# A change to a kernel

A Trainium2 kernel in raw Bass. Each change is traced through the code before it is run; then its result is given, and at the end why.

## The inputs

From the reference program:

~~~python
D_MODEL = 1024
BATCH = 1
SEQ = 128
DEPTH = 1
DEC_BATCH = 1
DEC_SEQ = 512
PAST_LEN = 256
GRID_W = 64
N_HEADS = 8
HEAD_DIM = 64
V_HEAD_DIM = 2 * HEAD_DIM
Q_WIDTH = N_HEADS * 2 * HEAD_DIM
ATTN_WIDTH = N_HEADS * V_HEAD_DIM
ROPE_AXIS_DIM = HEAD_DIM // 2
ROPE_BASE = 10000.0
Q_BLOCK = 128
CHUNK = 128
GMLP_WIDTH = D_MODEL
N_GMLP_GROUPS = 8
GMLP_GROUP_DIM = GMLP_WIDTH // N_GMLP_GROUPS
N_EXPERTS = 16
EC_CAPACITY_FACTOR = 2
D_EXPERT = 2048
IN_WIDTH = 2 * Q_WIDTH + ATTN_WIDTH + 2 * GMLP_WIDTH + 2 * D_MODEL
EPS = 1e-6
kernel_name = "hybrid_diffattn_gmlp_ecmoe_prefix_step"
_drawn_inputs = setup_inputs
def setup_inputs(seed: int = 0) -> dict:
    key = jax.random.key(seed)
    ks = jax.random.split(key, 32)
    f32 = jnp.float32
    nrm = lambda k, shape, s: jax.random.normal(k, shape, f32) * s
    D = D_MODEL
    return {
        'x_prompt': nrm(ks[0], (BATCH, SEQ, D), 1.0),
        'x_sample': nrm(ks[1], (DEC_BATCH, DEC_SEQ, D), 1.0),
        'cache_k': nrm(ks[2], (DEC_BATCH, DEPTH, PAST_LEN, N_HEADS, 2, HEAD_DIM), 1.0),
        'cache_v': nrm(ks[3], (DEC_BATCH, DEPTH, PAST_LEN, N_HEADS, V_HEAD_DIM), 1.0),
        'c': nrm(ks[4], (DEC_BATCH, D), 1.0),
        'c_ctx': nrm(ks[5], (D,), 1.0),
        'w_ada': nrm(ks[6], (DEPTH, D, 6 * D), D ** -0.5),
        'b_ada': nrm(ks[7], (DEPTH, 6 * D), 0.02),
        'norm1_g': 1.0 + nrm(ks[8], (DEPTH, D), 0.02),
        'norm2_g': 1.0 + nrm(ks[9], (DEPTH, D), 0.02),
        'w_in': nrm(ks[10], (DEPTH, D, IN_WIDTH), D ** -0.5),
        'q_norm_g': 1.0 + nrm(ks[11], (DEPTH, HEAD_DIM), 0.02),
        'k_norm_g': 1.0 + nrm(ks[12], (DEPTH, HEAD_DIM), 0.02),
        'lambda_q1': nrm(ks[13], (DEPTH, HEAD_DIM), 0.1),
        'lambda_k1': nrm(ks[14], (DEPTH, HEAD_DIM), 0.1),
        'lambda_q2': nrm(ks[15], (DEPTH, HEAD_DIM), 0.1),
        'lambda_k2': nrm(ks[16], (DEPTH, HEAD_DIM), 0.1),
        'subln_g': 1.0 + nrm(ks[17], (DEPTH, V_HEAD_DIM), 0.02),
        'gmlp_ln_g': 1.0 + nrm(ks[18], (DEPTH, GMLP_WIDTH), 0.02),
        'gmlp_ln_b': nrm(ks[19], (DEPTH, GMLP_WIDTH), 0.02),
        'w_spatial': nrm(ks[20], (DEPTH, N_GMLP_GROUPS, CHUNK, CHUNK), CHUNK ** -0.5),
        'b_spatial': 1.0 + nrm(ks[21], (DEPTH, N_GMLP_GROUPS, CHUNK), 0.02),
        'w_out': nrm(ks[22], (DEPTH, D, D), D ** -0.5),
        'w_router': nrm(ks[23], (DEPTH, D, N_EXPERTS), D ** -0.5),
        'w_gate_e': nrm(ks[24], (DEPTH, N_EXPERTS, D, D_EXPERT), D ** -0.5),
        'w_up_e': nrm(ks[25], (DEPTH, N_EXPERTS, D, D_EXPERT), D ** -0.5),
        'w_down_e': nrm(ks[26], (DEPTH, N_EXPERTS, D_EXPERT, D), D_EXPERT ** -0.5),
    }
def setup_inputs(seed=0):
    import zlib
    import numpy as np
    out = dict(_drawn_inputs(seed))
    spreads = {}
    factors = {'norm1_g': 3.367,
     'norm2_g': 2.952,
     'q_norm_g': 8.0,
     'k_norm_g': 3.112,
     'lambda_q1': 4.781,
     'lambda_k1': 5.044,
     'lambda_q2': 4.768,
     'lambda_k2': 4.994,
     'subln_g': 3.882,
     'gmlp_ln_g': 5.567,
     'gmlp_ln_b': 5.296,
     'b_spatial': 4.607}
    for name, (base, spread) in spreads.items():
        noise = np.random.default_rng([zlib.crc32(name.encode()), seed]).standard_normal(out[name].shape)
        drawn = base * np.exp(spread * noise) if base else spread * noise
        out[name] = __import__('jax').numpy.asarray(drawn.astype(out[name].dtype))
    for name, factor in factors.items():
        out[name] = (out[name] * factor).astype(out[name].dtype)
    return out
~~~

## The kernel

This version passes the check below. Parts that the changes do not touch are left out, as marked.

~~~python
from contextlib import ExitStack
import numpy as np
import concourse.bass as bass
from concourse import mybir
F32 = mybir.dt.float32
F32R = mybir.dt.float32r
U32 = mybir.dt.uint32
ALU = mybir.AluOpType
ACT = mybir.ActivationFunctionType
AX = mybir.AxisListType
P = 128
D = 1024
KT = D // P
LAT = 512
CTX = 128
NL = LAT // P
NT = NL + CTX // P
TOK = LAT + CTX
PAST = 256
NPAST = PAST // P
H = 8
HD = 64
VD = 128
G = 8
E = 16
FE = 2048
CAP_L = 2 * LAT // E
CAP_C = 2 * CTX // E
CAP = CAP_L + CAP_C
# ... lines 30 to 32 left out
CW = 512
# ... lines 34 to 37 left out
NR = 6
NP = 3
NSPLIT = 4
BLOCKS = ([("ada", a) for a in range(4)]
# ... lines 42 to 48 left out
EC = 24
# ... lines 50 to 52 left out
FIRST_B = BLOCKS.index(("gb", 0))
RAW_SLOT = [n % NRAW if n < 2 * FIRST_B else n % 2 for n in range(PRE)]
EXPERT_SLOT = [2, 0, 1] + list(range(NRAW, NRAWE))
RAW_BEFORE = [RAW_SLOT.count(s) for s in range(NRAWE)]
def raw_before(n):
    before = [m for m in range(n) if RAW_SLOT[m] == RAW_SLOT[n]]
# ... lines 59 to 64 left out
SPLIT = [n for n in range(PRE) if BLOCKS[n // 2][0] != "ada"]
SPLIT_AT = {n: i for i, n in enumerate(SPLIT)}
# ... lines 67 to 70 left out
def split_before(n):
    before = [m for m in SPLIT[:SPLIT_AT[n]] if split_slot(m) == split_slot(n)]
# ... lines 73 to 89 left out
STAGED = [(b, t) for b, (kind, _) in enumerate(BLOCKS) if kind in ("v", "zu") for t in range(NT)]
STAGE_AT = {s: n for n, s in enumerate(STAGED)}
NSTAGE = 3
# ... lines 93 to 97 left out
def multiplied(n):
    return sum(1 for m in range(n + 1) if stores_of(m) == 0)
NU = H * NT
def unit_keys(u):
    return (0, NPAST + NL) if u % NT < NL else (NPAST + NL, 1)
GROUPS_QK = 3
HALVES = 2 * NT
# ... lines 105 to 110 left out
def unit_groups(u):
    h, t = u // NT, u % NT
    own = groups_a(u - 2) if u >= 2 else []
    qk = [group_qk(h + 1, t - 1)] if 1 <= t <= GROUPS_QK and h + 1 < H else []
    return own, qk
TRANSPOSED = [group_qk(0, g) for g in range(GROUPS_QK)]
# ... lines 117 to 119 left out
GROUP_AT = {g[:3]: n for n, g in enumerate(TRANSPOSED)}
# ... lines 121 to 127 left out
def in_tail(n):
    return TRANSPOSED[n][0] == "a" and TRANSPOSED[n][1] >= NU - 3
def weigh_bank(u):
    return 7 if u >= NU - 3 and u % 2 == 1 else 5
def head_bank(n):
    if n < GROUPS_QK or in_tail(n) and TRANSPOSED[n][2]:
        return 6
    return 4 if TRANSPOSED[n][0] == "a" else 6 + (gates_of(QK_UNIT[of_kind(n, "qk")]) + 1) % 2
SG_STEP = {4 * fb + 2: fb for fb in range(4)}
HID_STEP = {4 * fb + 4: fb for fb in range(4)}
HT_STEP = {4 * fb + 5: fb for fb in range(4)}
HTO_STEP = {4 * fb + 6: fb for fb in range(4)}
YE_STEP = 20
XT_STEP = {17: 0, 18: 1}
XM_STEP = {18: 0, 19: 1}
XH_STEP = {19: 0, 20: 1}
XL_STEP = {21: 0, 22: 1}
AHEAD = NSPLIT - 1
ORDER = [NL] + list(range(NL))
# ... lines 147 to 173 stand in the diff
    if step[0] in "WX":
        return [step]
    return [(step[0], step[1], i) for i in range({"C": 1, "T": 2, "L": 1, "A": 1, "J": 1, "F": 1}.get(step[0], 0))]
P2 = [p for step in STEPS for p in pieces_of(step)]
def emptied_piece2(n):
    act = P2[n][0] == "X"
    return "act" if act else "dve", sum(1 for p in P2[:n + 1] if (p[0] == "X") == act)
def constants():
    half = HD // 4
# ... lines 183 to 185 left out
    ang = np.concatenate([row, row, col, col], axis=-1).astype(np.float32)
    sign = np.repeat(np.array([-1, 1, -1, 1], np.float32), half)
    cos = np.ones((TOK, HD), np.float32)
    sin = np.zeros((TOK, HD), np.float32)
# ... lines 190 to 200 left out
def trunk_program(nc, A, O_y, O_ys, O_k, O_v):
# ... lines 202 to 240 left out
    def place(name, shape, dt=F32, offset=None):
        size = 4 * int(np.prod(shape[1:]))
        o = at[0] if offset is None else offset
        assert o + size <= end, (name, o + size - end)
        if offset is None:
            at[0] += (size + 31) // 32 * 32
        return nc.alloc_sbuf_tensor_at(name, list(shape), dt, offset=o)
# ... lines 248 to 256 left out
    mcol = place("mcol", [P, 4, KT, 2])
    amp1 = place("amp1", [P, KT, 2])
    amp2 = place("amp2", [P, KT, 2])
    var = place("var", [P, 40])
    root = place("root", [P, 40])
    rstd = place("rstd", [P, 40])
    newton = place("newton", [P, 40])
    lam = place("lam", [P, 8])
    w_r = place("w_r", [P, KT, E])
    g_sub = place("g_sub", [P, VD])
    KEEP = at[0]
# ... lines 268 to 279 left out
    WORK = at[0]
# ... lines 281 to 295 left out
    v_h1 = place("v_h1", [P, NPAST + NT, P])
# ... lines 297 to 302 left out
    at[0] = base + 2 * SLOT
    qT_hi = place("qT_hi", [P, 2, TOK], F32R)
    qT_lo0 = place("qT_lo0", [P, TOK], F32R)
    assert at[0] <= base + NRAW * SLOT
    qT_lo = [qT_lo0, qT_lo1]
    gate_s = place("gate_s", [P, NT, CW], offset=WORK - 4 * NT * CW)
    at[0] = KEEP
    kT_hi = place("kT_hi", [P, 2, PAST + TOK], F32R)
    kT_lo = place("kT_lo", [P, 2, PAST + TOK], F32R)
# ... lines 312 to 317 stand in the diff
    rst = place("rst", [P, NT, 4])
    assert at[0] <= WORK
    at[0] = WORK + 4 * NT * D
    o_t = place("o_t", [P, NT, D])
    q_h = place("q_h", [P, NT, P])
    k_h = place("k_h", [P, NPAST + NT, P])
    v_h = [place("v_h0", [P, NPAST + NT, P]), v_h1]
    m_hi = place("m_hi", [P, NT, KT, P], F32R, offset=MID)
    m_lo = place("m_lo", [P, NT, KT, P], F32R, offset=MID + 4 * KT * TOK)
    x2 = place("x2", [P, NT, D], offset=WORK)
    xw = place("xw", [P, 2 * CW], offset=WORK + 4 * NT * D)
# ... lines 329 to 339 stand in the diff
    affL = [place(f"affL{i}", [2 * E, LAT // 2]) for i in range(2)]
    affC = [place(f"affC{i}", [E, CTX]) for i in range(2)]
    others = place("others", [CAP_L, E])
    older = place("older", [CAP_L, E])
    chosen = place("chosen", [CAP_L, E])
    assert at[0] <= KEEP + 4 * (5 * NT + 2 * NPAST) * P
    at[0] = KEEP + 4 * (5 * NT + 2 * NPAST) * P + 8 * D
    gate_l = place("gate_l", [2 * E, CAP_L])
    idx_ul = place("idx_ul", [2 * E, CAP_L], U32)
    idx_fl = place("idx_fl", [2 * E, CAP_L])
    gate_r = place("gate_r", [2 * E, CAP_L])
    idx_rl = place("idx_rl", [2 * E, CAP_L])
    gate_x = place("gate_x", [E, CAP])
    idx_ux = place("idx_ux", [E, CAP_C], U32)
    idx_fx = place("idx_fx", [E, CAP])
    assert at[0] <= WORK - 512
# ... lines 356 to 379 left out
    bank_all = nc.alloc_psum_tensor("banks", [P, 8, CW], F32)
    def bank(i):
        return bank_all[:, i, :]
    with ctx:
# ... lines 384 to 389 left out
        dve_self, pool_self = sems("dve_self pool_self")
        rows_in, const_in, x_load, lam_in, wsp_in, ln_in, wr_in = sems("rows_in const_in x_load lam_in wsp_in ln_in wr_in")
        rowsT_done, cols_ready, cond_ready, lam_sums, lam_exps = sems("rowsT_done cols_ready cond_ready lam_sums lam_exps")
        var_ready, log_ready, root_done = sems("var_ready log_ready root_done")
        ssum_ready, xn_ready, h_hi_ready, h_ready = sems("ssum_ready xn_ready h_hi_ready h_ready")
        ada_done, m4_ready, conv_done, conv_ready = sems("ada_done m4_ready conv_done conv_ready")
# ... lines 396 to 401 left out
        stage_mul, zn_pre, zn_ready = sems("stage_mul zn_pre zn_ready")
# ... lines 403 to 405 left out
        tr_emptied = {"qk": sem("qk_lo"), "a": sem("aT_ready")}
        sc_done, max_done, exp_done = ([sem(f"{n}{i}") for i in range(2)] for n in ("sc_done", "max_done", "exp_done"))
# ... lines 408 to 411 left out
        p2_done, p2_emptied, p2_out_act, rstd2_ready, wrs_ready, ones_ready = sems("p2_done p2_emptied p2_out_act rstd2_ready wrs_ready ones_ready")
# ... lines 413 to 429 left out
        def wait_read(eng, n):
            b = n // 2
            kind, j = BLOCKS[b]
            if kind == "wo":
                eng.wait_ge(p2_done, P2.index(("W", ORDER[-1] if j else NT - 1, j)) + 1)
            elif b >= FIRST_B:
                eng.wait_ge(half_done, HALVES * (b - FIRST_B) + HALVES - 1 + n % 2)
            else:
                eng.wait_ge(piece_done, PIECE_AT[b, NT - 1] + 1)
        def wait_emptied(eng, step):
            who, count = emptied_piece2(P2.index(step))
            eng.wait_ge(p2_out[who], count)
        @block.sync
        def _(sp):
# ... lines 444 to 457 left out
            sp.dma_start(rows[32:40, :], A["b_spatial"].rearrange("z g p -> (z g) p")).then_inc(rows_in, 16)
            sp.dma_start(rows[40:NROWS, :], A["b_ada"].rearrange("z (k p) -> (z k) p", p=P)).then_inc(rows_in, 16)
            sp.dma_start(ident[:, :], A["ident"]).then_inc(rows_in, 16)
# ... lines 461 to 465 left out
            sp.dma_start(hilo[:, :], A["hilo"]).then_inc(const_in, 16)
            sp.dma_start(pick[:, :, :].rearrange("p a b -> p (a b)"), A["pick"]).then_inc(const_in, 16)
            sp.dma_start(b12[:, :], A["b_ada"].rearrange("z (a n) -> (z a) n", n=CW)).then_inc(const_in, 16)
            def load_qk(h):
                if h >= 1:
                    sp.wait_ge(tr_done, transposed_upto("qk", h - 1))
                c = slice(h * P, h * P + P)
                sp.dma_start(q_h[:, :, :], tiles(q_d)[:, :, c]).then_inc(qk_in, 16)
                sp.dma_start(k_h[:, 0:NPAST], ck[:, :, h, :]).then_inc(qk_in, 16)
                sp.dma_start(k_h[:, NPAST:], tiles(k_d)[:, :, c]).then_inc(qk_in, 16)
# ... lines 476 to 524 left out
            def expert_loads(e, last):
                for i in range(EC):
# ... lines 527 to 530 left out
                    src = expert_source(e, j) if j < EC else expert_source(e + 1, j - EC)
# ... lines 532 to 534 left out
                    sp.dma_start(raw_slot(slot), src).then_inc(raw_in[slot], 16)
# ... lines 536 to 540 left out
        def _(act):
            def hi(n):
                act.wait_ge(raw_in[RAW_SLOT[n]], raw_count(n))
                before = split_before(n)
                if before is not None:
                    wait_read(act, before)
# ... lines 547 to 555 left out
            def take_root(n, width, c=0):
                act.wait_ge(var_ready, n + 1)
                nc.scalar.activation(root[:, c:c + width], var[:, c:c + width], ACT.Sqrt).then_inc(root_done, 1)
            act.wait_ge(cols_ready, 1)
            nc.scalar.activation(cond[:, :, 0:2], cols[:, 0:16].rearrange("p (a k) -> p k a", k=KT), ACT.Silu).then_inc(cond_ready, 1)
            def take_ada(j):
# ... lines 562 to 564 left out
                nc.scalar.activation(m4[:, j % 2, :], bank(ADA_BANK.get(j, 6)), ACT.Copy).then_inc(m4_ready, 1)
# ... lines 566 to 573 left out
            def copy_out(want):
                while seen[0] < want:
                    n = seen[0]
                    what, which, first, k = TRANSPOSED[n]
# ... lines 578 to 589 left out
            roots = [1]
            qk_pending = []
            for b in range(FIRST_B):
# ... lines 593 to 595 left out
                if b == 4:
                    act.wait_ge(lam_sums, 1)
                    nc.scalar.activation(lam[:, 2:4], lam[:, 0:2], ACT.Exp).then_inc(lam_exps, 1)
# ... lines 599 to 605 left out
                if kind == "ada":
                    if j >= 1:
                        take_ada(j)
                    if j == 3:
                        for p in range(2 * NT):
                            act.wait_ge(piece_out_dve, p + 1)
                            src = stage[:, p % NSTAGE, :]
                            if p < KT:
                                out = h_hi[:, p, 0:LAT]
                            else:
                                k0 = 4 * (p - KT)
                                out = h_hi[:, k0:k0 + 4, LAT:TOK]
                                src = src.rearrange("p (k t) -> p k t", k=4)
                            nc.scalar.activation(out, src, ACT.Copy).then_inc(h_hi_ready, 1)
# ... lines 620 to 622 left out
                for t in range(NT):
# ... lines 624 to 642 left out
                    else:
                        s = STAGE_AT[b, t]
                        if s >= NSTAGE:
# ... lines 646 to 648 left out
                            else:
                                act.wait_ge(stage_mul, multiplied(m))
# ... lines 651 to 654 left out
                    if b == FIRST_B - 1 and 1 <= t <= GROUPS_QK:
                        copy_out(t)
            def gate(m):
                act.wait_ge(half_done, 2 * m + 2)
                if m >= NT:
                    act.wait_ge(gate_mul, m - NT + 1)
                nc.scalar.activation(gate_s[:, m % NT, :], bank(6 + m % 2), ACT.Tanh, scale=0.5).then_inc(gate_out, 1)
            def output(u):
                act.wait_ge(pv_done, u + 1)
                if u == 0:
                    act.wait_ge(root_done, roots[0])
                h, t = u // NT, u % NT
                ps, scale = bank(weigh_bank(u))[:, 0:P], rinv[:, u % NR, 0:1]
# ... lines 668 to 673 stand in the diff
            for u in range(NU):
                own, qk = unit_groups(u)
                if own:
                    copy_out(GROUP_AT[own[0][:3]] + 1)
                nk = unit_keys(u)[1] * P
                for s in range(2):
                    act.wait_ge(max_done[s], u + 1)
                    if u >= NP and s == 0:
                        act.wait_ge(tr_done, transposed_upto("a", u - NP))
                    out = (p_0, p_1)[s][:, u % NP, 0:nk]
                    nc.scalar.activation(out, bank_all[:, 2 * s:2 * s + 2, :].rearrange("p a n -> p (a n)")[:, 0:nk], ACT.Exp,
                                         bias=nbias[:, u % 2, s:s + 1], scale=HD ** -0.5,
                                         accum_out=rsum[:, u % NP, s:s + 1]).then_inc(exp_done[s], 1)
# ... lines 687 to 692 stand in the diff
                if u % HALVES == HALVES - 3:
                    hi(2 * (FIRST_B + u // HALVES + 1))
                if u % HALVES == HALVES - 2 and u + 2 < NU:
# ... lines 696 to 711 stand in the diff
            for what, t, *half in STEPS:
                if what == "T":
                    for half in range(2):
                        n = P2.index(("T", t, half))
# ... lines 716 to 723 stand in the diff
                    hi_expert(t)
                elif what == "O":
                    output(NU - 2)
                    output(NU - 1)
                elif what == "N":
                    half = half[0]
                    if half == 0:
                        act.wait_ge(x2_first, t + 1)
                    else:
# ... lines 733 to 736 left out
                elif what == "R":
                    take_rsqrt(1, t)
                elif what == "S":
# ... lines 740 to 743 left out
                    nc.scalar.activation(xn[p % 2][:, :], x2[:, t, :], ACT.Copy, scale=rstd[:, t:t + 1]).then_inc(xn2_ready, 1)
                elif what == "D":
                    act.wait_ge(p2_done, P2.index(("W", ORDER[-1], 1)) + 1)
                    for out, src in ((amp_x, amp2[:, :, :]), (shift_x, mcol[:, 2, :, :])):
                        nc.scalar.activation(out[:, :, 0:CAP_L], src[:, :, 0:1].broadcast_to([P, KT, CAP_L]), ACT.Copy).then_inc(ampx_ready, 1)
                        nc.scalar.activation(out[:, :, CAP_L:CAP], src[:, :, 1:2].broadcast_to([P, KT, CAP_C]), ACT.Copy).then_inc(ampx_ready, 1)
                elif what == "X":
                    half = half[0]
                    n = P2.index((what, t, half))
                    act.wait_ge(p2_done, n + 1)
                    if PLACE[t] >= 2 and half == 0:
                        act.wait_ge(p2_done, P2.index(("L", ORDER[PLACE[t] - 2], 0)) + 1)
# ... lines 756 to 763 left out
            wait_emptied(act, P2[-1])
# ... lines 765 to 801 left out
        def _(dve):
            chain = [0]
            def link(ins):
                chain[0] += 1
                ins.then_inc(dve_self, 1)
                dve.wait_ge(dve_self, chain[0])
            def lo(n):
                dve.wait_ge(hi_done, SPLIT_AT[n] + 1)
                slot = split_slot(n)
                nc.vector.tensor_tensor(w_lo[:, slot], raw[:, RAW_SLOT[n]], w_hi[:, slot], ALU.subtract).then_inc(lo_done, 1)
# ... lines 812 to 818 left out
            def ask_root(ins):
                ins.then_inc(var_ready, 1)
            def finish_root(width, signal=None, c=0):
                rooted[0] += 1
                dve.wait_ge(root_done, rooted[0])
# ... lines 824 to 839 left out
            dve.wait_ge(var_ready, 1)
            finish_root(NT)
            for t in range(NT):
                nc.vector.tensor_scalar(x_in[:, t, :], x_in[:, t, :], rstd[:, t:t + 1], None, ALU.mult).then_inc(xn_ready, 1)
            def conv(a):
                dve.wait_ge(conv_done, a + 1)
                if a in GATES:
# ... lines 847 to 849 left out
                    nc.vector.tensor_scalar(grow[:, g % 2, :], bank(7)[0:2, :], 0.5 if g < 2 else 1.0, None, ALU.mult).then_inc(conv_ready, 1)
                else:
                    bias = cols[:, 40 + 4 * a:44 + 4 * a].unsqueeze(2).broadcast_to([P, 4, 2])
                    nc.vector.tensor_tensor(mcol[:, VEC[a], 4 * (a % 2):4 * (a % 2) + 4, :], bank(7)[:, 0:8].rearrange("p (k c) -> p k c", c=2),
                                            bias, ALU.add).then_inc(conv_ready, 1)
                dve.wait_ge(conv_ready, a + 1)
# ... lines 856 to 866 left out
            def qk_first():
                n = pending[0]
                dve.wait_ge(piece_out_act, emptied_before(PIECE_AT[n, NT - 1] + 1, "act"))
                nc.vector.tensor_reduce(var[:, 0:8 * NT], qk_sq[:, :, :].rearrange("p t (s d) -> p (t s) d", d=HD), axis=AX.X,
                                        op=ALU.add).then_inc(sq_free, 1)
                dve.wait_ge(sq_free, i_qk[0] + 1)
                nc.vector.tensor_scalar(var[:, 0:8 * NT], var[:, 0:8 * NT], 1.0 / HD, EPS, ALU.mult, ALU.add).then_inc(var_ready, 1)
            def qk_rest():
                i = i_qk[0]
                dve.wait_ge(var_ready, rooted[0] + 1)
# ... lines 877 to 885 left out
                nc.vector.tensor_tensor(qk_raw[i % 2][:, :, :], qk_raw[i % 2][:, :, :], qk_swp[i % 2][:, :, :], ALU.add).then_inc(qk_ready, 1)
                i_qk[0] += 1
                pending.clear()
            def qk_low(n):
                what, which, first, _ = TRANSPOSED[n]
                dve.wait_ge(qk_hi, of_kind(n + 1, "qk"))
                for hi, out, src in qk_parts(which, first, bank(head_bank(n))):
                    last = nc.vector.tensor_tensor(out, src, hi, ALU.subtract)
                last.then_inc(tr_emptied["qk"], 1)
            for b in range(FIRST_B):
# ... lines 896 to 902 left out
                if kind == "ada" and b < 4:
                    if j >= 1:
                        conv(j - 1)
                    if j == 3:
# ... lines 907 to 924 left out
                        nc.vector.tensor_reduce(lam[:, 0:2], lamv[:, :, :].rearrange("p (a b) d -> p a b d", b=2)[:, :, 0, :], axis=AX.X,
                                                op=ALU.add).then_inc(lam_sums, 1)
# ... lines 927 to 946 left out
                if (kind, j) == ("v", 1):
# ... lines 948 to 950 left out
                    nc.vector.tensor_scalar(var[:, 0:NT], mv[:, :, 1], EPS, None, ALU.add).then_inc(var_ready, 1)
                    dve.wait_ge(var_ready, rooted[0] + 1)
# ... lines 953 to 957 left out
                for t in range(NT):
# ... lines 959 to 964 left out
                    if kind == "zu":
# ... lines 966 to 968 left out
                        nc.vector.tensor_tensor(w, w, stage[:, s % NSTAGE, :], ALU.mult).then_inc(stage_mul, 1)
# ... lines 970 to 975 left out
                if b == SPATIAL_AFTER:
                    for i in range(2 * NT):
# ... lines 978 to 982 left out
                        nc.vector.tensor_tensor(w, bank(n % RING).rearrange("p (g c) -> p g c", c=P), bias, ALU.add).then_inc(piece_out_dve, 1)
                    dve.wait_ge(piece_out_dve, emptied_before(PIECE_AT["sp", 2 * NT - 1] + 1, "dve"))
            amplitude(amp2, 3, 24)
            def combine(u):
                p, nk = u % NP, unit_keys(u)[1] * P
                rin = rinv[:, u % NR, :]
                dve.wait_ge(exp_done[0], u + 1)
                dve.wait_ge(exp_done[1], u + 1)
                link(nc.vector.reciprocal(rin, rsum[:, p, :]))
                link(nc.vector.scalar_tensor_tensor(out=rin[:, 1:2], in0=rsum[:, p, 0:1], scalar=lam[:, 5:6], in1=rin[:, 1:2],
                                                    op0=ALU.mult, op1=ALU.mult))
                nc.vector.scalar_tensor_tensor(out=p_0[:, p, 0:nk], in0=p_1[:, p, 0:nk], scalar=rin[:, 1:2], in1=p_0[:, p, 0:nk],
                                               op0=ALU.mult, op1=ALU.add).then_inc(a_done, 1)
            def gated(m):
                k, t = m // NT, m % NT
                dve.wait_ge(gate_out, m + 1)
                if k == 2:
                    dve.wait_ge(og_ready, 3 * NT + t + 1)
# ... lines 1001 to 1027 stand in the diff
                r, t, v = rstd[:, c:c + width], newton[:, c:c + width], var[:, c:c + width]
                link(nc.vector.tensor_tensor(t, r, r, ALU.mult))
                link(nc.vector.tensor_tensor(t, t, v, ALU.mult))
                link(nc.vector.tensor_scalar(t, t, -0.5, 1.5, ALU.mult, ALU.add))
                last = nc.vector.tensor_tensor(r, r, t, ALU.mult)
                if signal is None:
                    link(last)
# ... lines 1035 to 1053 stand in the diff
                    link(nc.vector.scalar_tensor_tensor(out=w, in0=gate_s[:, t, :], scalar=1.0, in1=w, op0=ALU.add, op1=ALU.mult))
                    for h in range(H):
                        c = slice(h * VD, (h + 1) * VD)
                        last = nc.vector.scalar_tensor_tensor(out=o_t[:, t, c], in0=o_t[:, t, c], scalar=rstd[:, t * H + h:t * H + h + 1],
# ... lines 1058 to 1082 stand in the diff
                        dve.wait_ge(mhi_ready, 2 * t + half + 1)
                        c = slice(4 * half, 4 * half + 4)
                        nc.vector.tensor_tensor(m_lo[:, t, c, :], ps.rearrange("p (k t) -> p k t", k=4), m_hi[:, t, c, :],
                                                ALU.subtract).then_inc(p2_emptied, 1)
                elif what == "W":
                    step = (what, t, *half)
                    half = half[0]
                    if t == 0 and half == 0:
                        dve.wait_ge(gate1_in, 32)
                    dve.wait_ge(x2_in[t], 16)
                    ps = piece2(step)
                    c = slice(half * CW, (half + 1) * CW)
                    s = (t + half) % 2
                    own = xw[:, s * CW:s * CW + CW]
                    nc.vector.tensor_tensor(own, ps, gate1[:, int(t == NL), c], ALU.mult).then_inc(p2_emptied, 1)
                    wait_emptied(dve, step)
                    last = nc.vector.tensor_tensor(x2[:, t, c], x2[:, t, c], own, ALU.add).then_inc((x2_first, x2_ready)[half], 1)
                elif what == "N":
                    dve.wait_ge(x2_sq, SQUARES.index((t, half[0])) + 1)
                    part = newton[:, 24 + t:25 + t]
                    if half[0] == 0:
                        link(nc.vector.tensor_scalar(part, newton[:, 8 + t:9 + t], 1.0 / D, EPS, ALU.mult, ALU.add))
                    else:
                        nc.vector.tensor_scalar(var[:, t:t + 1], newton[:, 16 + t:17 + t], 1.0 / D, part, ALU.mult, ALU.add).then_inc(var_ready, 1)
                elif what == "R":
                    finish_rsqrt(1, t, (rstd2_ready, PLACE[t] + 1))
                elif what == "L":
                    g = LG_PLACE[t]
                    nc.vector.scalar_tensor_tensor(out=lg[:, g, :], in0=piece2((what, t, 0))[:, 0:E], scalar=rstd[:, t:t + 1], in1=cst[:, int(t == NL), :],
                                                   op0=ALU.mult, op1=ALU.add).then_inc(p2_emptied, 1)
# ... lines 1113 to 1124 stand in the diff
                    else:
                        nc.vector.tensor_copy(affC[0][:, :], ps[0:E, 0:CTX]).then_inc(p2_emptied, 1)
                    wait_emptied(dve, (what, t, 0))
                elif what == "K":
                    latent = t < CAP_L // 8
                    rnd = t if latent else t - CAP_L // 8
                    rounds, aff, gates, places = (CAP_L // 8, affL, gate_l, idx_ul) if latent else (CAP_C // 8, affC, gate_x[:, CAP_L:CAP], idx_ux)
                    c = slice(8 * rnd, 8 * rnd + 8)
                    now, then = aff[rnd % 2][:, :], aff[(rnd + 1) % 2][:, :]
                    link(nc.vector.max(gates[:, c], now))
                    found = nc.vector.max_index(places[:, c], gates[:, c], now)
                    if rnd < rounds - 1:
                        link(nc.vector.match_replace(then, gates[:, c], now, -1.0))
                    elif latent:
                        nc.vector.tensor_copy(gate_r[:, :], gate_l[:, ::-1]).then_inc(top_ready, 1)
                        link(found)
                        nc.vector.tensor_copy(idx_fl[:, :], idx_ul[:, :])
                        nc.vector.tensor_copy(idx_rl[:, :], idx_ul[:, ::-1]).then_inc(top_ready, 1)
                    else:
                        link(found)
                        link(nc.vector.tensor_copy(idx_fx[:, CAP_L:CAP], idx_ux[:, :]))
                        nc.vector.tensor_scalar(idx_fx[:, CAP_L:CAP], idx_fx[:, CAP_L:CAP], float(LAT), None, ALU.add).then_inc(idx_ready, 1)
                elif what == "J" and t == 0:
# ... lines 1148 to 1152 left out
                    nc.vector.tensor_tensor(gate_c[0:CAP_L, :], gate_a, older[:, :], ALU.max).then_inc(p2_emptied, 1)
                    wait_emptied(dve, (what, t, 0))
                elif what == "J":
# ... lines 1156 to 1160 left out
                    nc.vector.tensor_copy(idx_g[0:CAP_L, :], older[:, :]).then_inc(idxg_ready, 1)
                    for i in range(2):
                        last = nc.vector.tensor_scalar(idx_l[i][:, :], older[:, :], 2.0, float(i), ALU.mult, ALU.add)
                    last.then_inc(p2_emptied, 1)
                elif what == "F":
                    ps = piece2(("F", 0, 0))
                    nc.vector.tensor_copy(idx_g[CAP_L:CAP, :], ps[CAP_L:CAP, 0:E]).then_inc(idxg_ready, 1)
                    for i in range(2):
                        nc.vector.tensor_scalar(idx_c[i][:, :], ps[0:CAP_C, E:2 * E], 2.0, float(i - 2 * LAT), ALU.mult, ALU.add)
                    nc.vector.tensor_copy(gate_c[CAP_L:CAP, :], ps[CAP_L:CAP, 2 * E:3 * E]).then_inc(p2_emptied, 1)
            wait_emptied(dve, P2[-1])
            def col(a, x):
                return a[:, x:x + 1] if isinstance(x, int) else a[:, bass.ds(x, 1)]
            def tokens_modulated(e, half):
# ... lines 1175 to 1179 left out
                nc.vector.tensor_tensor(xm[:, c], xm[:, c], shift_x[:, k, :].rearrange("p k c -> p (k c)"), ALU.add).then_inc(xs_done, 1)
# ... lines 1181 to 1233 left out
        def _(pool):
            pool.wait_ge(ada_done, 3)
            for i, name in enumerate(["lambda_q1", "lambda_k1", "lambda_q2", "lambda_k2"]):
                pool.dma_start(lamv[:, i, :], A[name].broadcast_to([P, HD])).then_inc(lam_in, 16)
            pool.dma_start(g_sub[:, :], A["subln_g"].broadcast_to([P, VD])).then_inc(lam_in, 16)
            pool.dma_start(w_sp[:, :, :], A["w_spatial"].rearrange("z g p q -> p (z g) q")).then_inc(wsp_in, 16)
            pool.wait_ge(ada_done, 6)
            for i, name in enumerate(["q_norm_g", "k_norm_g"]):
                pool.dma_start(tab[:, i, :, :, :].rearrange("p a t d -> p (a t d)"), A["rope"]).then_inc(lam_in, 16)
                pool.dma_start(gain[:, i, :], A[name].broadcast_to([P, HD])).then_inc(lam_in, 16)
            pool.dma_start(w_r[:, :, :], A["w_router"].rearrange("z (k p) e -> p (z k) e", p=P)).then_inc(wr_in, 16)
            for p in range(2 * NT):
                pool.wait_ge(h_hi_ready, p + 1)
                src = stage[:, p % NSTAGE, :]
                if p < KT:
                    h, l = h_hi[:, p, 0:LAT], h_lo[:, p, 0:LAT]
                else:
                    k0 = 4 * (p - KT)
                    h, l = h_hi[:, k0:k0 + 4, LAT:TOK], h_lo[:, k0:k0 + 4, LAT:TOK]
                    src = src.rearrange("p (k t) -> p k t", k=4)
                nc.gpsimd.tensor_tensor(l, src, h, ALU.subtract).then_inc(h_ready, 1)
            def swapped_part(i):
# ... lines 1256 to 1260 left out
                nc.gpsimd.tensor_tensor(v, v, rstd[:, 0:8 * NT].unsqueeze(2).broadcast_to([P, 8 * NT, HD]), ALU.mult).then_inc(pool_self, 1)
# ... lines 1262 to 1267 left out
            def gate_store(g):
                a = GATES[g]
                pool.wait_ge(conv_ready, a + 1)
                pool.dma_start(gate_d[:, g // 2, (g % 2) * CW:(g % 2 + 1) * CW], grow[:, g % 2, :]).then_inc(grow_out[g % 2], 16)
            def qk_store(which):
# ... lines 1273 to 1276 left out
                src = qk_raw[i % 2]
                pool.dma_start(tiles(k_d if kind == "k" else q_d)[:, :, c:c + CW], src[:, :, :]).then_inc(qk_out[i % 2], 16)
                if kind == "k":
                    pool.dma_start(out_k[:, c:c + CW], src[:, NL, :]).then_inc(qk_out[i % 2], 16)
            of_before = None
            for b in range(4, FIRST_B):
# ... lines 1283 to 1290 left out
                if BLOCKS[b - 1][0] == "ada" and BLOCKS[b - 1][1] in GATES:
                    gate_store(GATES.index(BLOCKS[b - 1][1]))
                if (kind, j) == ("zv", 0):
# ... lines 1294 to 1296 left out
                    pool.dma_start(ln_g[:, :], A["gmlp_ln_g"].broadcast_to([P, D])).then_inc(ln_in, 16)
                    pool.dma_start(ln_b[:, :], A["gmlp_ln_b"].broadcast_to([P, D])).then_inc(ln_in, 16)
                if kind == "v":
                    for t in range(NT):
                        if j == 1:
                            pool.wait_ge(zn_pre, t + 1)
                            nc.gpsimd.tensor_tensor(ob[:, t, :], ob[:, t, :], ln_b[:, :], ALU.add).then_inc(zn_ready, 1)
                        n = STAGE_AT[b, t]
                        pool.wait_ge(piece_out_act, emptied_before(PIECE_AT[b, t] + 1, "act"))
# ... lines 1306 to 1318 stand in the diff
                pool.indirect_dma_start(xg[:, :], None, xn_d, bass.IndirectOffsetOnAxis(ap=idx_g[:, e:e + 1], axis=0)).then_inc(xg_in, 16)
            def scatter(e, half):
                pool.wait_ge(yeg_ready, 2 * e + half + 1)
                if e >= 1:
                    pool.wait_ge(y_added[half], 32 * e)
                c = slice(half * CW, (half + 1) * CW)
                pool.indirect_dma_start(y_half[0], bass.IndirectOffsetOnAxis(ap=idx_l[half][:, e:e + 1], axis=0), yeg[0:CAP_L, c], None,
                                        compute_op=ALU.add).then_inc(y_added[half], 16)
                pool.indirect_dma_start(y_half[1], bass.IndirectOffsetOnAxis(ap=idx_c[half][:, e:e + 1], axis=0), yeg[CAP_L:CAP, c], None,
                                        compute_op=ALU.add).then_inc(y_added[half], 16)
# ... lines 1329 to 1333 left out
            wait_emptied(pool, P2[-1])
# ... lines 1335 to 1342 left out
        def _(pe):
# ... lines 1344 to 1362 left out
            def conv(a):
                pe.wait_ge(m4_ready, a + 1)
                if a >= 1:
                    pe.wait_ge(conv_ready, a)
# ... lines 1367 to 1405 left out
            def transposes(want):
                while done[0] < want:
                    n = done[0]
                    what, which, first, k = TRANSPOSED[n]
                    if of_kind(n, what):
                        pe.wait_ge(tr_emptied[what], of_kind(n, what) - int(in_tail(n) and in_tail(n - 1)))
                    if what == "qk" and n >= GROUPS_QK:
                        pe.wait_ge(gate_out, gates_of(QK_UNIT[of_kind(n, "qk")]))
# ... lines 1414 to 1417 left out
                    for i in range(k):
                        m = first + i
                        if what == "a":
                            src = p_0[:, which % NP, m * P:(m + 1) * P]
                        else:
                            src = q_h[:, m, :] if m < NT else k_h[:, m - NT, :]
# ... lines 1424 to 1479 left out
            def scores(u):
                h, t = u // NT, u % NT
                k0, nk = unit_keys(u)
# ... lines 1483 to 1498 left out
            def weigh(u):
                h = u // NT
                k0, nk = unit_keys(u)
# ... lines 1502 to 1515 left out
            for u in range(NU):
                own, qk = unit_groups(u)
# ... lines 1518 to 1533 left out
            def piece2(step):
                n = P2.index(step)
                if n >= RING:
                    wait_emptied(pe, P2[n - RING])
                return bank(n % RING)
# ... lines 1539 to 1693 left out
~~~

## The check

Each version is built for the chip and then run in the instruction-level simulator with its race detector on. The run must end, and the outputs must be finite and agree with the reference within bounds. A version can fail by a data race, a semaphore race, a deadlock, NaN or inf, wrong values, a read of memory that it has not written, or a refusal by the build. The simulator fills memory that was never written with NaN and refuses most reads of bytes that still belong to an earlier tile.

## Change 1, to the kernel above

~~~diff
--- before.py
+++ after.py
@@ -147,27 +147,27 @@
 PLACE = {t: p for p, t in enumerate(ORDER)}
 def second_halves():
     first = ORDER[0]
-    steps = [("C", 0), ("X", first, 0), ("N", first, 0), ("W", first, 1), ("N", first, 1), ("R", first), ("X", ORDER[1], 0), ("E", 0)]
+    steps = [("C", 0), ("N", first, 0), ("W", first, 1), ("X", first, 0), ("X", ORDER[1], 0), ("N", first, 1), ("R", first)]
     for p in range(1, NT):
         t, before = ORDER[p], ORDER[p - 1]
-        steps += [("X", before, 1), ("S", before), ("N", t, 0), ("W", t, 1), ("N", t, 1)]
-        if p == NT - 1:
-            steps += [("X", t, 1)]
-        steps += [("L", before)]
+        steps += [("X", before, 1)]
+        steps += {2: [("A", 1)], 3: [("F", 0)]}.get(p, [])
+        steps += [("S", before), ("N", t, 0)]
+        steps += {1: [("E", 0)], 3: [("E", 1)]}.get(p, [])
+        steps += [("W", t, 1), ("L", before), ("N", t, 1)]
         if p < NT - 1:
             steps += [("P", before), ("R", t), ("X", ORDER[p + 1], 0)]
-        if p == 2:
-            steps += [("E", 1), ("A", 1), ("K", CAP_L // 8), ("K", CAP_L // 8 + 1)]
-        if p == 3:
-            steps += [("F", 0)]
+        steps += {1: [("G", 0), ("U", 1)], 2: [("K", CAP_L // 8), ("K", CAP_L // 8 + 1)], 3: [("G", 1)]}.get(p, [])
     last = ORDER[-1]
-    return steps + [("R", last), ("P", before), ("L", last), ("P", last), ("A", 0), ("S", last), ("D", 0)] + [("K", i) for i in range(CAP_L // 8)] + [("J", 0), ("J", 1)]
-STEPS = [("M", 0), ("T", 0), ("O", 0), ("B", 0), ("M", 1), ("T", 1), ("Q", 0), ("M", 2), ("W", 0, 0), ("T", 2), ("M", 3), ("W", 1, 0), ("T", 3), ("M", 4),
-         ("W", 2, 0), ("T", 4), ("B", 1), ("W", 3, 0), ("B", 2), ("W", 4, 0), ("V", 0)] + second_halves()
-BEFORE = {("T", 1): ("W", 0, 0), ("T", 2): ("W", 1, 0), ("T", 3): ("W", 2, 0), ("T", 4): ("W", 3, 0)}
+    return steps + [("X", last, 1), ("R", last), ("P", before), ("L", last), ("P", last), ("U", 0), ("A", 0), ("S", last), ("D", 0)] \
+        + [("K", i) for i in range(CAP_L // 8)] + [("J", 0), ("J", 1)]
+STEPS = [("M", 0), ("T", 0), ("O", 0), ("B", 0), ("Q", 0), ("M", 1), ("Q", 1), ("W", 0, 0), ("T", 1), ("H", 0), ("M", 2), ("T", 2), ("M", 3), ("W", 1, 0), ("T", 3), ("M", 4),
+         ("W", 2, 0), ("T", 4), ("B", 1), ("W", 3, 0), ("B", 2), ("W", 4, 0)] + second_halves()
+BEFORE = {("T", 2): ("W", 1, 0), ("T", 3): ("W", 2, 0), ("T", 4): ("W", 3, 0)}
 BEFORE.update({("X", ORDER[p - 1], 1): ("W", ORDER[p], 1) for p in range(1, NT)})
 SQUARES = [step[1:] for step in STEPS if step[0] == "N"]
-EARLY_TILES = 2
+EARLY_TILES = 1
+ROUTER_UNIT = 5
 LG_PLACE = [0, 2, 1, 3, 4]
 GROUP = [range(NL), range(NL, NT)]
 def pieces_of(step):
@@ -312,6 +312,10 @@
     nbias = place("nbias", [P, 2, 2])
     rsum = place("rsum", [P, NP, 2])
     rinv = place("rinv", [P, NR, 2])
+    w_rs = place("w_rs", [P, 2, KT, E])
+    w_rc = place("w_rc", [P, 2, KT, E])
+    cpart = place("cpart", [P, 2, E])
+    ones = place("ones", [P, P])
     assert at[0] <= WORK - 4 * NT * CW
     at[0] = WORK - 512
     lg = place("lg", [P, NT, E])
@@ -329,11 +333,7 @@
     p_sq = place("p_sq", [P, D], offset=WORK + 4 * NT * D + 4 * D)
     xn = [place(f"xn{i}", [P, D], offset=WORK + 8 * NT * D + 4 * D * i) for i in range(2)]
     gate1 = place("gate1", [P, 2, D], offset=KEEP)
-    h2T = [place(f"h2T{i}", [P, KT, P], offset=KEEP + 4 * (5 * NT + 2 * NPAST) * P + 4 * D * i) for i in range(2)]
-    w_rs = place("w_rs", [P, 2, KT, E], offset=WORK + 8 * NT * D + 8 * D)
-    w_rc = place("w_rc", [P, 2, KT, E], offset=WORK + 4 * NT * D + 8 * D)
-    cpart = place("cpart", [P, 2, E], offset=WORK + 4 * NT * D + 8 * D + 8 * KT * E)
-    ones = place("ones", [P, P], offset=WORK + 4 * NT * D + 8 * D + 8 * KT * E + 8 * E)
+    h2T = [place(f"h2T{i}", [P, KT, P], offset=WORK + 4 * NT * D + 12 * D + 4 * D * i) for i in range(2)]
     cst = place("cst", [P, 2, E], offset=KEEP + 8 * D)
     affs = at[0]
     at[0] = KEEP + 4 * (3 * NT + 2 * NPAST) * P
@@ -668,6 +668,14 @@
                 nc.scalar.activation(o_t[:, t, h * P:(h + 1) * P], ps, ACT.Copy, scale=scale).then_inc(o_ready, 1)
                 nc.scalar.activation(sq_junk[:, u % 2, :], ps, ACT.Square, scale=scale,
                                      accum_out=var[:, t * H + h:t * H + h + 1]).then_inc(osq_ready, 1)
+            roots.append(0)
+            def take_rsqrt(width, c):
+                act.wait_ge(var_ready, roots[0] + 1)
+                roots[0] += 1
+                nc.scalar.activation(root[:, c:c + width], var[:, c:c + width], ACT.Ln).then_inc(log_ready, 1)
+                act.wait_ge(log_ready, roots[1] + 1)
+                roots[1] += 1
+                nc.scalar.activation(rstd[:, c:c + width], root[:, c:c + width], ACT.Exp, scale=-0.5).then_inc(root_done, 1)
             for i in range(2):
                 act.wait_ge(grow_out[i], 32)
             act.wait_ge(stage_mul, multiplied(len(STAGED) - 1))
@@ -687,6 +695,8 @@
                 copy_out(seen[0] + len(own[1:]))
                 if u % 2 == 0:
                     gate(u // 2)
+                if u == NU - 1:
+                    take_rsqrt(H * EARLY_TILES, 0)
                 if u >= 3:
                     output(u - 3)
                 copy_out(seen[0] + len(qk))
@@ -696,16 +706,7 @@
                     hi(2 * (FIRST_B + u // HALVES + 1) + 1)
                 if u == NU - 2:
                     nc.scalar.preload_act_table_set("natural_log_exp_and_others")
-            def take_rsqrt(width, c):
-                act.wait_ge(var_ready, roots[0] + 1)
-                roots[0] += 1
-                nc.scalar.activation(root[:, c:c + width], var[:, c:c + width], ACT.Ln).then_inc(log_ready, 1)
-                act.wait_ge(log_ready, roots[1] + 1)
-                roots[1] += 1
-                nc.scalar.activation(rstd[:, c:c + width], root[:, c:c + width], ACT.Exp, scale=-0.5).then_inc(root_done, 1)
-            roots.append(0)
             copy_out(seen[0] + 1)
-            take_rsqrt(H * EARLY_TILES, 0)
             output(NU - 3)
             copy_out(transposed_upto("a", NU - 1))
             hi(PRE - 3)
@@ -716,8 +717,9 @@
                         act.wait_ge(p2_done, n + 1)
                         nc.scalar.activation(m_hi[:, t, 4 * half:4 * half + 4, :], bank(n % RING).rearrange("p (k t) -> p k t", k=4),
                                              ACT.Copy).then_inc(mhi_ready, 1)
-                elif what == "Q":
+                elif what == "Q" and t == 0:
                     take_rsqrt(H * (NT - EARLY_TILES), H * EARLY_TILES)
+                elif what == "H":
                     hi(PRE - 2)
                     hi(PRE - 1)
                 elif what == "E":
@@ -1001,27 +1003,15 @@
                 j = k % 2
                 w = (ob if k < 2 else o_t)[:, t, j * CW:(j + 1) * CW]
                 nc.vector.scalar_tensor_tensor(out=w, in0=gate_s[:, t, :], scalar=1.0, in1=w, op0=ALU.add, op1=ALU.mult).then_inc(gate_mul, 1)
-            dve.wait_ge(stage_mul, multiplied(len(STAGED) - 1))
-            for u in range(NU):
-                own, qk = unit_groups(u)
-                nk = unit_keys(u)[1] * P
-                for s in range(2):
-                    dve.wait_ge(sc_done[s], u + 1)
-                    nb = nbias[:, u % 2, s:s + 1]
-                    src = bank_all[:, 2 * s:2 * s + 2, :].rearrange("p a n -> p (a n)")[:, 0:nk]
-                    link(nc.vector.tensor_reduce(nb, src, axis=AX.X, op=ALU.max))
-                    nc.vector.tensor_scalar(nb, nb, -HD ** -0.5, None, ALU.mult).then_inc(max_done[s], 1)
-                if u >= 1:
-                    combine(u - 1)
-                if u % 2 == 1 and u // 2 < 3 * NT:
-                    gated(u // 2)
-                if u % HALVES == HALVES - 2:
-                    lo(2 * (FIRST_B + u // HALVES + 1))
-                if u % HALVES == HALVES - 1 and u + 1 < NU:
-                    lo(2 * (FIRST_B + u // HALVES + 1) + 1)
-                for g in qk:
-                    qk_low(GROUP_AT[g[:3]])
-            combine(NU - 1)
+            def router_weights():
+                dve.wait_ge(wr_in, 16)
+                for c in range(2):
+                    last = nc.vector.tensor_tensor(w_rc[:, c, :, :], w_r[:, :, :], mcol[:, 2, :, c:c + 1].broadcast_to([P, KT, E]), ALU.mult)
+                link(last)
+                nc.vector.tensor_reduce(cpart[:, :, :], w_rc[:, :, :, :].rearrange("p c k e -> p c e k"), axis=AX.X, op=ALU.add).then_inc(wrs_ready, 1)
+                for c in range(2):
+                    nc.vector.tensor_tensor(w_rs[:, c, :, :], w_r[:, :, :], amp2[:, :, c:c + 1].broadcast_to([P, KT, E]),
+                                            ALU.mult).then_inc(wrs_ready, 1)
             def finish_rsqrt(width, c, signal):
                 rooted[0] += 1
                 dve.wait_ge(root_done, rooted[0])
@@ -1035,19 +1025,50 @@
                 else:
                     last.then_inc(signal[0], 1)
                     dve.wait_ge(*signal)
-            def heads_root(first, last):
+            def heads_ask(first, last):
                 c = slice(first * H, last * H)
                 dve.wait_ge(osq_ready, NU - NT + last)
                 nc.vector.tensor_scalar(var[:, c], var[:, c], 1.0 / VD, EPS, ALU.mult, ALU.add).then_inc(var_ready, 1)
+            def heads_finish(first, last):
                 dve.wait_ge(var_ready, rooted[0] + 1)
                 finish_rsqrt((last - first) * H, first * H, None)
-            heads_root(0, EARLY_TILES)
+            dve.wait_ge(stage_mul, multiplied(len(STAGED) - 1))
+            for u in range(NU):
+                own, qk = unit_groups(u)
+                nk = unit_keys(u)[1] * P
+                if u == ROUTER_UNIT:
+                    router_weights()
+                for s in range(2):
+                    dve.wait_ge(sc_done[s], u + 1)
+                    nb = nbias[:, u % 2, s:s + 1]
+                    src = bank_all[:, 2 * s:2 * s + 2, :].rearrange("p a n -> p (a n)")[:, 0:nk]
+                    link(nc.vector.tensor_reduce(nb, src, axis=AX.X, op=ALU.max))
+                    nc.vector.tensor_scalar(nb, nb, -HD ** -0.5, None, ALU.mult).then_inc(max_done[s], 1)
+                if u == NU - 1:
+                    heads_ask(0, EARLY_TILES)
+                if u >= 1:
+                    combine(u - 1)
+                if u % 2 == 1 and u // 2 < 3 * NT:
+                    gated(u // 2)
+                if u % HALVES == HALVES - 2:
+                    lo(2 * (FIRST_B + u // HALVES + 1))
+                if u % HALVES == HALVES - 1 and u + 1 < NU:
+                    lo(2 * (FIRST_B + u // HALVES + 1) + 1)
+                for g in qk:
+                    qk_low(GROUP_AT[g[:3]])
+            combine(NU - 1)
+            heads_finish(0, EARLY_TILES)
             def piece2(step):
                 n = P2.index(step)
                 dve.wait_ge(p2_done, n + 1)
                 return bank(n % RING)
             for what, t, *half in STEPS:
-                if what == "M":
+                if what == "C":
+                    nc.vector.memset(gate_x[:, :], 0.0)
+                    link(nc.vector.memset(idx_fx[:, :], 0.0))
+                    nc.vector.tensor_copy(cst[:, :, :].rearrange("p c e -> p (c e)"), piece2(("C", t, 0))[:, 0:2 * E]).then_inc(p2_emptied, 1)
+                    wait_emptied(dve, ("C", t, 0))
+                elif what == "M":
                     dve.wait_ge(gate_out, 3 * NT + t + 1)
                     dve.wait_ge(og_ready, NU - NT + t + 1)
                     w = o_t[:, t, CW:]
@@ -1058,25 +1079,11 @@
                                                               in1=ob[:, t, c], op0=ALU.mult, op1=ALU.add)
                     last.then_inc(merged, 1)
                 elif what == "Q":
-                    heads_root(EARLY_TILES, NT)
+                    (heads_ask, heads_finish)[t](EARLY_TILES, NT)
                 elif what == "B":
                     lo(PRE - 3 + t)
-                elif what == "E":
+                elif what == "G":
                     lo_expert(t)
-                elif what == "C":
-                    nc.vector.tensor_copy(cst[:, :, :].rearrange("p c e -> p (c e)"), piece2(("C", t, 0))[:, 0:2 * E]).then_inc(p2_emptied, 1)
-                    wait_emptied(dve, ("C", t, 0))
-                elif what == "V":
-                    nc.vector.memset(gate_x[:, :], 0.0)
-                    link(nc.vector.memset(idx_fx[:, :], 0.0))
-                    dve.wait_ge(wr_in, 16)
-                    for c in range(2):
-                        last = nc.vector.tensor_tensor(w_rc[:, c, :, :], w_r[:, :, :], mcol[:, 2, :, c:c + 1].broadcast_to([P, KT, E]), ALU.mult)
-                    link(last)
-                    nc.vector.tensor_reduce(cpart[:, :, :], w_rc[:, :, :, :].rearrange("p c k e -> p c e k"), axis=AX.X, op=ALU.add).then_inc(wrs_ready, 1)
-                    for c in range(2):
-                        nc.vector.tensor_tensor(w_rs[:, c, :, :], w_r[:, :, :], amp2[:, :, c:c + 1].broadcast_to([P, KT, E]),
-                                                ALU.mult).then_inc(wrs_ready, 1)
                 elif what == "T":
                     for half in range(2):
                         ps = piece2((what, t, half))
@@ -1113,12 +1120,13 @@
                     wait_emptied(dve, (what, t, 0))
                     link(nc.vector.tensor_reduce(rst[:, g, 2:3], lg[:, g, :], axis=AX.X, op=ALU.max))
                     nc.vector.tensor_scalar(rst[:, g, 0:1], rst[:, g, 2:3], -1.0, None, ALU.mult).then_inc(lgb_ready, 1)
-                elif what == "A":
+                elif what == "U":
                     group = GROUP[t]
                     g, n = slice(group[0], group[-1] + 1), len(group)
                     dve.wait_ge(lge_ready, max(PLACE[m] for m in group) + 1)
                     link(nc.vector.reciprocal(rst[:, g, 3:4], rst[:, g, 1:2]))
                     nc.vector.tensor_tensor(lg[:, g, :], lg[:, g, :], rst[:, g, 3:4].broadcast_to([P, n, E]), ALU.mult).then_inc(aff_ready, 1)
+                elif what == "A":
                     ps = piece2((what, t, 0))
                     if t == 0:
                         nc.vector.tensor_copy(affL[0][:, :], ps[0:2 * E, 0:LAT // 2]).then_inc(p2_emptied, 1)
@@ -1306,13 +1314,13 @@
                         pool.dma_start(v_d[t * P:(t + 1) * P, c:c + CW], stage[:, n % NSTAGE, :]).then_inc(stage_out[n % NSTAGE], 16)
                         if stores_of(n) == 2:
                             pool.dma_start(out_v[:, c:c + CW], stage[:, n % NSTAGE, :]).then_inc(stage_out[n % NSTAGE], 16)
+            pool.wait_ge(conv_ready, 12)
+            nc.gpsimd.memset(ones[:, :], 1.0).then_inc(ones_ready, 1)
             for u in range(NU):
                 h, t = u // NT, u % NT
                 pool.wait_ge(o_ready, u + 1)
                 w = o_t[:, t, h * P:(h + 1) * P]
                 nc.gpsimd.tensor_tensor(w, w, g_sub[:, :], ALU.mult).then_inc(og_ready, 1)
-            pool.wait_ge(p2_done, P2.index(("T", 2, 1)) + 1)
-            nc.gpsimd.memset(ones[:, :], 1.0).then_inc(ones_ready, 1)
             def gather(e):
                 if e >= 1:
                     pool.wait_ge(xt_done, 2 * e)
~~~

### Trace

1. The hunks, in order.
 - `second_halves`/`STEPS`: X, E, A, K and F are reordered. G, U, H and a second Q are added, V is gone, and `("T",1)` leaves `BEFORE`. `EARLY_TILES` goes from 2 to 1, and `ROUTER_UNIT = 5` is new.
 - Placement: `w_rs`, `w_rc`, `cpart`, `ones` now follow `rinv`. `h2T` moves to WORK+4·NT·D+12·D.
 - ACT: `take_rsqrt` is defined earlier, and its first call is at u = 39. Q splits into Q0 (rsqrt) and H (the `hi` calls).
 - DVE: `router_weights` runs at u = 5. `heads_root` splits into `heads_ask` and `heads_finish`. The memsets move to C, E becomes G, and A splits into U and A.
 - Pool: the `ones` memset moves ahead of the unit loop, behind `conv_ready` 12.

2. Placement of the router buffers. `kT_hi` and `kT_lo` are 2·896·4 = 7168 B each, so `nbias` starts at KEEP+14336. The three small tiles take 32+32+64 B. Then `w_rs` is 14464..15488, `w_rc` ..16512, `cpart` ..16640, `ones` ..17152. The assert needs 17152 ≤ WORK−KEEP−10240. WORK is set after left-out lines, so the sum cannot be formed. `gate1` (KEEP..8192), `cst` (8192..8320) and the affinity tiles (9728..12992) do not reach 14464. `gate_l` starts at 14848+8192 = 23040. None of these overlaps.

3. Placement of `h2T`. `o_t` spans WORK+20480..WORK+40960 (D = 1024, 4096 B per tile). `h2T0` covers `o_t` tile 3 and `h2T1` covers tile 4; `xn` starts at WORK+40960, exactly where `h2T1` ends. Does ACT write `h2T` while PE still reads `o_t`? The X steps are ACT's and wait `act.wait_ge(p2_done, n + 1)` with n beyond ("T",4,1). The last transposes of `o_t` have completed by then. Closed by that wait.

4. `router_weights` at u = 5. It waits `wr_in` 16 for `w_r`. `w_rc` takes `mcol`, whose conversions were waited with `conv_ready`; `link(last)` precedes the reduction. `amp2` is produced earlier on the same engine by `amplitude(amp2, 3, 24)`, whose body is left out. The operands are all SBUF on VectorE, and shapes match at [P, 8, 16]. `ones` is a Pool write to SBUF, signalled by `ones_ready`. Which phase-1 buffers lay at those bytes is in left-out lines.

5. The first root request. DVE at u = 39 calls `heads_ask(0, 1)`, which waits `osq_ready` ≥ 40−5+1 = 36. ACT's iteration 38 runs `output(35)`, the 36th increment. Could a cycle arise? Iteration 38 needs `max_done` 39 (given by DVE at u = 38), `gate(19)` with `gate_mul` 15 (given by u = 29), and unit 35's product, whose `combine(35)` ran at DVE u = 36. None of these is after `heads_ask` on DVE. ACT at u = 39 then waits `var_ready`, which DVE has given ahead of `combine(38)`. No cycle shows here. Unit 35 is head 7 of tile 0, so `var[:, 0:8]` is complete. ACT's later `output(36)` writes column 15, outside 0:8.

6. Table set. `preload_act_table_set` stands at the end of u = 38. `gate(19)` (Tanh) is earlier in that iteration, and u = 39 has no gate. Ln and Exp share the natural_log_exp set, as the Trainium skill on ScalarE activation LUTs states. No fault.

7. The remaining roots. `heads_finish(0, 1)` after `combine(39)` refines `rstd[:, 0:8]`: tile 0 only. The DVE order is then M0, (T0), B0, Q0, M1, Q1. Q0 is `heads_ask(1, 5)`: it waits `osq_ready` 40, scales `var[:, 8:40]` and increments `var_ready`. Q1 is `heads_finish(1, 5)`, the first place with `dve.wait_ge(root_done, rooted[0])` for columns 8:40.

8. What does M1 read? Its per-head instruction has `scalar=rstd[:, t * H + h:t * H + h + 1]`, so with t = 1 it reads columns 8..15. Its waits are `gate_out` 3·5+1+1 = 17 and `og_ready` 40−5+1+1 = 37. Neither says anything about the second rsqrt. In the version before, `EARLY_TILES = 2` put columns 8..15 into the first, finished root, so M1 was covered there.

9. Who writes columns 8..15? ACT at Q0 runs `take_rsqrt(32, 8)`: it waits `var_ready`, does Ln, waits `log_ready`, and writes `rstd[:, 8:40]` by Exp with `root_done`. ACT's write needs only Q0's request, which precedes M1. DVE's read of `rstd[:, 8:16]` comes before Q1's wait on `root_done`. Could another semaphore order the two? M1's `link` waits only on `dve_self`. B0's `lo(PRE - 3)` stands before Q0. `merged` is DVE's own signal, and Q0 on ACT waits no `merged`. So neither the write before the read nor the read before the write is enforced.

10. Is it perhaps masked by older data? Columns 8..15 held phase-1 rstd values, so the read would be finite but stale, or unrefined. The M1 output would be wrong too. M2, M3 and M4 all come after Q1 and are covered.

11. Other places. In C, `link` covers the `idx_fx` memset and `wait_emptied` covers `cst`. C is first on DVE and in `P2` among the second halves, so the `p2_emptied` counts keep P2 order. X(ORDER[2],0) follows L(ORDER[0]) in the list, so the `h2T` reuse wait can be met. G, H, U and Q yield no pieces through the `.get(step[0], 0)` default. U1 precedes A1 and U0 precedes A0, and `lge_ready` for group 1 needs only PLACE 0, given at L(ORDER[0]) of p = 1 if its increment, which is left out, stands there. PE's handling and the SP waits are left out.

12. Weighing. The certain fault is M1 on VectorE reading `rstd[:, 8:16]` while ScalarE's Exp writes `rstd[:, 8:40]`, with the only `root_done` wait one step later. It holds on every schedule because no chain of waits exists. Wrong values would follow from it, but the race detector should meet the unordered pair first. The unsummable space assert and the unseen phase-1 neighbours are lesser possibilities. The forecast is a data race.

Verdict before the run: it fails with a data race (chance of passing: 4 in 100).

### Result

The version failed with a data race.

~~~text
RaceCondition: Single-core race (core 0)
READ(rstd_61) without proper synchronization with prior op WRITE(rstd_61) which is Activation instruction #445, but this READ is only synchronized with Activation instructions through #443.
Prior Instruction I-1603 : ACT Activation wait:S[log_ready]>=2 out=[dt.float32@rstd_61_set+8:[[40, 128], [1, 32]]] in=[dt.float32@root_60_set+8:[[40, 128], [1, 32]], 0, -0.5, 0] func=ActivationFunctionType.Exp  update:S[root_done]++1
Current Instruction I-3241 : DVE TensorScalarPtr wait:S[dve_self]>=218 out=[dt.float32@o_t_111_set+1024:[[5120, 128], [1, 128]]] in=[dt.float32@o_t_111_set+1024:[[5120, 128], [1, 128]], dt.float32@rstd_61_set+8:[[40, 128], [1, 1]], dt.float32@ob_88_set+1024:[[5120, 128], [1, 128]]] op0=AluOpType.mult reverse0=False op1=AluOpType.add reverse1=False apply_transpose=False is_tensor_scalar_addr=False is_scalar_tensor_tensor=True is_tensor_tensor_scan=False negate_second_output=False 
~~~

## Trying a fix

Steps 8 and 9: I-3241 is M1's head 0 (`o_t`+1024) reading `rstd`+8; I-1603, ACT #445, wrote 32 columns there; DVE had synchronized through #443. M1 must follow Q1. `EARLY_TILES = 2` would deadlock `heads_ask` against `output(36)`; B0 can fill the gap.

~~~diff
--- before.py
+++ after.py
@@ -162,5 +162,5 @@
     return steps + [("X", last, 1), ("R", last), ("P", before), ("L", last), ("P", last), ("U", 0), ("A", 0), ("S", last), ("D", 0)] \
         + [("K", i) for i in range(CAP_L // 8)] + [("J", 0), ("J", 1)]
-STEPS = [("M", 0), ("T", 0), ("O", 0), ("B", 0), ("Q", 0), ("M", 1), ("Q", 1), ("W", 0, 0), ("T", 1), ("H", 0), ("M", 2), ("T", 2), ("M", 3), ("W", 1, 0), ("T", 3), ("M", 4),
+STEPS = [("M", 0), ("T", 0), ("O", 0), ("Q", 0), ("B", 0), ("Q", 1), ("M", 1), ("W", 0, 0), ("T", 1), ("H", 0), ("M", 2), ("T", 2), ("M", 3), ("W", 1, 0), ("T", 3), ("M", 4),
          ("W", 2, 0), ("T", 4), ("B", 1), ("W", 3, 0), ("B", 2), ("W", 4, 0)] + second_halves()
 BEFORE = {("T", 2): ("W", 1, 0), ("T", 3): ("W", 2, 0), ("T", 4): ("W", 3, 0)}
~~~

Q1 waits for `root_done` and links its last refinement before M1 reads columns 8 to 39, so M1 to M4 see finished roots. B0 needs only `hi(PRE - 3)`, which precedes the steps on ACT; Q0 needs outputs 38 and 39, which need no B0 in the printed code. The order of `P2` is unchanged, so its counts hold. A hidden fault in the reordered second halves, whose PE and SP lines are left out, is the main risk. Chance of passing: 73 in 100.

The patched version passed the check.

The run confirms that the new order passes; the patched version was not run on a chip. It cures the fault: M1's read now comes after Q1's wait and last refinement. M1 no longer runs between the request and the finish; B0 takes that place, so the split and `EARLY_TILES = 1` stay. M1 reads columns 8 to 15, not 8 to 39 as the try says; M2 to M4 read the rest and already followed Q1. The printed code shows no other place to mend. The run does not test `EARLY_TILES = 2`; that deadlock rests on the printed code.

## Why change 1 failed

The deciding rule is that a merge may read its columns of `rstd` only after a wait that orders ScalarE's write of them before the read, and after the refinement that follows; in this code both stand in `finish_rsqrt`, where the wait is on `root_done`. Before the change, `heads_root(0, EARLY_TILES)` did both ahead of the step list for tiles 0 and 1, which protected M1.

A chip would be harmed too. The Trainium skill's architecture overview says engines run in parallel and synchronize only through semaphores. M1 could take an old or half-replaced scale, and always takes it before refinement. Not run on a chip.

The trace in hindsight. The trace's forecast was right. The deciding steps 8 and 9 hold: the run reported the pair that they name.

Step 11's "given at L(ORDER[0])" for `lge_ready` is a guess, since its increment is left out.

The doubts in steps 2 and 4 about the space assert and the earlier tenants of those bytes rested on left-out lines. The patched version keeps this placement and passes, which settles them for the check. Step 10's effect on the values was not observed, since the run stopped at the race.

To carry over. When a batch computed on another engine is split into a request and a finish step, or its early part is made smaller, list every consumer's column range. Check that the finish step holding the semaphore wait precedes the first consumer of those columns on the engine that waits; a consumer on another engine must be ordered after the finish step by a semaphore.
